# A change to a kernel

A Trainium2 kernel in raw Bass. Each change is traced through the code before it is run; then its result is given, and at the end why.

## The inputs

From the reference program:

~~~python
D_MODEL = 1024
BATCH = 1
SEQ = 256
DEPTH = 2
N_MIXERS = 2
SB_HEADS = 16
SB_HEAD_DIM = D_MODEL // SB_HEADS
Q_BLOCK = 128
RET_HEADS = 8
RET_QK_DIM = D_MODEL // RET_HEADS
RET_V_DIM = 2 * RET_QK_DIM
RET_CHUNK = 128
ROPE_BASE = 10000.0
N_EXPERTS = 16
N_GROUPS = 4
EXPERTS_PER_GROUP = N_EXPERTS // N_GROUPS
TOP_K = 2
D_EXPERT = D_MODEL // 2
N_SB = (DEPTH + 1) // 2
N_RET = DEPTH // 2
DEEPNORM_ALPHA = (2 * DEPTH) ** 0.25
DEEPNORM_BETA = (8 * DEPTH) ** -0.25
LN_EPS = 1e-5
DEPTH_2 = 1
SSM_WIDTH = D_MODEL // 2
SSM_GROUP = 16
SSM_GROUPS = SSM_WIDTH // SSM_GROUP
SSM_STATE = 64
DT_MIN = 1e-3
DT_MAX = 1e-1
ATTN_HEADS = 8
ATTN_KV_HEADS = 2
HEAD_DIM = 64
ATTN_WIDTH = ATTN_HEADS * HEAD_DIM
IDX_HEADS = 8
IDX_DIM = 32
TOPK_MAX = 256
ROPE_THETA = 10000.0
NEG_BIG = -1e30
PEER_HEADS = 8
PEER_KEYS = 128
PEER_EXPERTS = PEER_KEYS * PEER_KEYS
PEER_KEY_DIM = 128
PEER_TOPK = 16
PEER_CHUNK = 128
NORM_EPS = 1e-6
IN_WIDTH = sum(IN_SPLITS)
_drawn_inputs = setup_inputs
def setup_inputs(seed=0):
    out = dict(first_inputs(seed))
    for name, value in second_inputs(seed + 1).items():
        if name != "x":
            out[name + "_2"] = value
    return out
def setup_inputs(seed=0):
    import zlib
    import numpy as np
    out = dict(_drawn_inputs(seed))
    spreads = {}
    factors = {'ret_gn_g': 2.8,
     'a_re_2': 200.0,
     'norm_f_g_2': 22.945,
     'a_im_2': 30.376,
     'log_dt_2': 30.824,
     'b_re_2': 37.92,
     'b_im_2': 37.152,
     'c_re_2': 35.232,
     'c_im_2': 38.168}
    for name, (base, spread) in spreads.items():
        noise = np.random.default_rng([zlib.crc32(name.encode()), seed]).standard_normal(out[name].shape)
        drawn = base * np.exp(spread * noise) if base else spread * noise
        out[name] = __import__('jax').numpy.asarray(drawn.astype(out[name].dtype))
    for name, factor in factors.items():
        out[name] = (out[name] * factor).astype(out[name].dtype)
    return out
~~~

## The kernel

This version passes the check below. Parts that the changes do not touch are left out, as marked.

~~~python
from contextlib import ExitStack
import concourse.bass as bass
import numpy as np
from concourse import mybir
from concourse.alu_op_type import AluOpType as ALU
F32 = mybir.dt.float32
BF16 = mybir.dt.bfloat16
I32 = mybir.dt.int32
F32R = mybir.dt.float32r
U32 = mybir.dt.uint32
ACT = mybir.ActivationFunctionType
AX = mybir.AxisListType
P = 128
T = 256
TT = T // P
D = 1024
# ... lines 17 to 44 left out
MODS = 3 * KD
SPLIT_K = 2 * KD
# ... lines 47 to 53 left out
class Core:
    def __init__(self, nc, ctx, inputs):
# ... lines 56 to 59 left out
        self.bank = ctx.enter_context(nc.psum_tensor("bank", [P, 8, 512], F32))
        self.consts = self.sb("consts", [P, 7, P])
        self.ident = self.consts[:, 0, :]
        self.tri_neg = self.consts[:, 1, :]
        self.ones_neg = self.consts[:, 2, :]
        self.swap128 = self.consts[:, 3, :]
        self.swap64 = self.consts[:, 4, :]
        self.swap32 = self.consts[:, 5, :]
        self.iota = self.consts[:, 6, :]
# ... lines 69 to 103 left out
    K.fetched = max(K.fetched, upto)
def wait_chunk(pe, K, n):
    pe.wait_ge(K.landed[n % RING], 16 * (n // RING + 1))
def feature_product(pe, K, n, xT, bank0, slot=None, land=None):
# ... lines 108 to 116 left out
def token_product(pe, K, n, xT, banks, cols=COLS, kt=KD, start=True, stop=True):
    wait_chunk(pe, K, n)
    w = K.ring[:, n % RING, 0:kt * cols].rearrange("p (k c) -> p k c", k=kt)
    for tt in range(TT):
# ... lines 121 to 126 left out
    def __init__(self, K, scope, name, n0, x=None, x_done=False):
        split = lambda n, shape: scope.enter_context(K.nc.sbuf_tensor(f"{name}_{n}", [P] + shape, F32R))
        self.K, self.n0 = K, n0
# ... lines 130 to 180 left out
        for tt in range(TT):
# ... lines 182 to 207 left out
    K.hT = sb("hT", [P, KD, T])
    K.mod = sb("mod", [P, 3 * D])
    K.ring = sb("ring", [P, RING, CHUNK])
    K.c_row = sb("c_row", [P, D])
    K.mods, K.mod_bias = sb("mods", [P, 4, MODS]), sb("mod_bias", [P, 4, MODS])
    K.ln_cols, K.cols = sb("ln_cols", [P, 2, 4, KD]), sb("cols", [P, 2, KD])
    K.router, K.router_b = sb("router", [P, KD, EXPERTS]), sb("router_b", [P, EXPERTS])
def split_buffers(K, scope):
    K.halves = scope.enter_context(K.nc.sbuf_tensor("halves", [P, 2, KD * T], F32R))
    K.x_hi, K.x_lo = (K.halves[:, i, :].rearrange("p (k t) -> p k t", k=KD) for i in range(2))
class Modulations:
    def __init__(self, K, scope, name, blocks, slots):
        self.K, self.blocks, self.slots = K, blocks, slots
        self.ring = scope.enter_context(K.nc.sbuf_tensor(f"{name}_mod_ring", [P, slots, D], F32))
        self.junk = K.mod[:, D:2 * D].bitcast(BF16).rearrange("p (b k) -> p b k", b=2)
        self.landed = [K.sem(f"{name}_mod_in{i}") for i in range(slots)]
        self.used = K.sem(f"{name}_mod_used")
    def fetch(self, sp, first, last):
        for b in range(first, last):
            if b >= self.slots:
                sp.wait_ge(self.used, b - self.slots + 1)
            row, p = self.blocks[b]
            sp.dma_start(self.ring[:, b % self.slots, :], self.K.A["ada_t"][row, p]).then_inc(self.landed[b % self.slots], 16)
    def fold(self, dve, first, last):
        c_wide = self.K.bank[:, 6:8, :].rearrange("p b c -> p (b c)")
        for b in range(first, last):
            row, p = self.blocks[b]
            dve.wait_ge(self.landed[b % self.slots], 16 * (b // self.slots + 1))
            if b >= 2:
                dve.wait_ge(self.used, b - 1)
            dve.tensor_tensor_reduce(out=self.junk[:, b % 2, :], in0=self.ring[:, b % self.slots, :], in1=c_wide, scale=1.0, scalar=0.0,
                                     op0=ALU.mult, op1=ALU.add, accum_out=self.K.mods[:, row, p:p + 1]).then_inc(self.used, 1)
def norm_columns(dve, c, K, norm, row):
    c.do(dve.tensor_tensor(K.mods[:, row, 0:SPLIT_K], K.mods[:, row, 0:SPLIT_K], K.mod_bias[:, row, 0:SPLIT_K], ALU.add))
    shift, scale = (K.mods[:, row, i:SPLIT_K:2] for i in range(2))
    c.step(dve.tensor_tensor(K.cols[:, 0, :], K.ln_cols[:, 0, norm, :], scale, ALU.mult))
    c.do(dve.tensor_tensor(K.cols[:, 1, :], K.ln_cols[:, 1, norm, :], scale, ALU.mult))
    c.do(dve.tensor_tensor(K.cols[:, 1, :], K.cols[:, 1, :], shift, ALU.add))
class GateRow:
    def __init__(self, K, name, row, banks):
        self.K, self.row, self.banks = K, row, banks
        self.column, self.diagonal, self.made, self.taken = (
            K.sem(f"{name}_gate_{s}") for s in ("column", "diagonal", "made", "taken"))
        self.diag = K.mod[:, 0:D].rearrange("p (k f) -> p k f", k=KD)
    def vector(self, dve):
        gate = self.K.mods[:, self.row, SPLIT_K:MODS]
        dve.tensor_tensor(gate, gate, self.K.mod_bias[:, self.row, SPLIT_K:MODS], ALU.add).then_inc(self.column, 1)
    def scalar_diagonal(self, act, ks=range(KD)):
        act.wait_ge(self.column, 1)
        for k in ks:
            gate = self.K.mods[:, self.row, SPLIT_K + k:SPLIT_K + k + 1]
            act.activation(self.diag[:, k, :], self.K.ident, ACT.Copy, scale=gate).then_inc(self.diagonal, 1)
    def tensor(self, pe):
        pe.wait_ge(self.diagonal, KD)
        for i in range(2):
            pe.matmul(self.K.bank[:, self.banks + i, :], self.K.ones_neg, self.diag[:, 4 * i:4 * i + 4, :], start=True,
                      stop=True).then_inc(self.made, 1)
    def scalar_take(self, act):
        for i in range(2):
# ... lines 267 to 272 stand in the diff
        for k in range(KD):
            out = K.bank[:, (6 + k // 2) % 8, (k % 2) * T + tt * P:(k % 2) * T + (tt + 1) * P]
            last = pe.transpose(out, h[:, tt, k * P:(k + 1) * P], K.ident)
    last.then_inc(turned, 1)
def evacuate_turned(act, K, turned, evac):
    act.wait_ge(turned, 1)
    for b in range(4):
        act.activation(K.hT[:, 2 * b:2 * b + 2, :], K.bank[:, (6 + b) % 8, :].rearrange("p (k t) -> p k t", k=2),
                       ACT.Copy).then_inc(evac, 1)
def router_logits(pe, K, norm, tt):
    pe.wait_ge(norm.h_first, tt + 1)
    pe.wait_ge(norm.h_second, tt + 1)
    for k in range(KD):
        pe.matmul(K.bank[:, 0, tt * EXPERTS:(tt + 1) * EXPERTS], K.hT[:, k, tt * P:(tt + 1) * P], K.router[:, k, :],
                  start=(k == 0), stop=(k == KD - 1))
class LayerNorm:
    def __init__(self, K, scope, name, s, split=False, last=False, by_half=False):
        self.K, self.s, self.split, self.last, self.by_half = K, s, split, last, by_half
        sb = lambda n, shape: scope.enter_context(K.nc.sbuf_tensor(f"{name}_norm_{n}", shape, F32))
        self.stats, self.mv, self.std = sb("stats", [P, TT, 2, 6]), sb("mv", [P, TT, 2]), sb("std", [P, TT])
        self.eps = sb("eps", [P, 1])
# ... lines 294 to 300 stand in the diff
                last = pe.transpose(self.K.bank[:, 4 + 2 * tt + half, k % 4 * P:(k % 4 + 1) * P],
                                    self.K.x[:, tt, k * P:(k + 1) * P], self.K.ident)
            last.then_inc(self.turned, 1)
    def scalar_std(self, act, tt):
        act.wait_ge(self.var_ready, tt + 1)
        act.activation(self.std[:, tt:tt + 1], self.mv[:, tt, 1:2], ACT.Sqrt, bias=self.eps[:]).then_inc(self.std_ready, 1)
    def scalar_take(self, act, tt):
        K, mine = self.K, slice(tt * P, (tt + 1) * P)
        act.wait_ge(self.turned, 2 * tt + 1)
        for k in range(4):
            last = act.activation(K.hT[:, k, mine], K.bank[:, 4 + 2 * tt, k * P:(k + 1) * P], ACT.Identity,
                                  bias=K.cols[:, 1, k:k + 1], scale=K.cols[:, 0, k:k + 1])
        last.then_inc(self.h_first, 1)
        if self.split:
            act.wait_ge(self.y_made, 2 * TT)
            for half, ready in ((0, self.h_first), (1, self.h_second)):
                act.wait_ge(ready, tt + 1)
                ks = slice(4 * half, 4 * half + 4)
                act.activation(K.x_hi[:, ks, mine], K.hT[:, ks, mine], ACT.Copy).then_inc(self.x_high, 1)
    def start(self, dve):
        self.c = Chain(dve, self.chain)
        self.c.step(dve.memset(self.eps[:], LN_EPS))
    def vector_half(self, dve, n, tt, half):
        K, c, s, cols = self.K, self.c, self.s, slice(half * 512, (half + 1) * 512)
        dve.wait_ge(self.y_made, n + 1)
        c.do(dve.tensor_tensor(s[:, tt, cols], K.bank[:, 2 * (1 - half) + tt if self.by_half else 2 * tt + half, :], K.mod[:, 2 * D + half * 512:2 * D + (half + 1) * 512],
                               ALU.mult))
        c.do(dve.scalar_tensor_tensor(s[:, tt, cols], K.x[:, tt, cols], ALPHA, s[:, tt, cols], ALU.mult, ALU.add))
        c.do(dve.bn_stats(self.stats[:, tt, half, :], s[:, tt, cols]))
    def vector_var(self, dve, tt):
        dve.bn_aggr(self.mv[:, tt, :], self.stats[:, tt, :, :]).then_inc(self.var_ready, 1)
    def vector_norm(self, dve, tt):
        K, c, s = self.K, self.c, self.s
        dve.wait_ge(self.std_ready, tt + 1)
        c.do(dve.reciprocal(self.std[:, tt:tt + 1], self.std[:, tt:tt + 1]))
        for half in range(2):
            cols = slice(half * 512, (half + 1) * 512)
            dve.tensor_scalar(K.x[:, tt, cols], s[:, tt, cols], self.mv[:, tt, 0:1], self.std[:, tt:tt + 1], ALU.subtract,
                              ALU.mult).then_inc(self.x_ready, 1)
    def vector_take(self, dve, tt):
        K, c, mine = self.K, self.c, slice(tt * P, (tt + 1) * P)
        dve.wait_ge(self.turned, 2 * tt + 2)
        for k in range(4, KD):
            last = dve.tensor_scalar(K.hT[:, k, mine], K.bank[:, 5 + 2 * tt, (k - 4) * P:(k - 3) * P], K.cols[:, 0, k:k + 1],
                                     K.cols[:, 1, k:k + 1], ALU.mult, ALU.add)
        last.then_inc(self.h_second, 1)
        if self.split:
            for half in range(2):
                dve.wait_ge(self.x_high, 2 * tt + half + 1)
# ... lines 350 to 354 left out
def stick_breaking_stage(K):
# ... lines 356 to 359 left out
    with ExitStack() as stage:
# ... lines 361 to 372 left out
        with ExitStack() as scope, nc.Block() as block:
# ... lines 374 to 399 left out
            def _(pe):
                pe.wait_ge(K.loaded, 32)
                for k in range(KD):
                    for tt in range(TT):
                        out = K.bank[:, k // 2, (k % 2) * T + tt * P:(k % 2) * T + (tt + 1) * P]
                        pe.transpose(out, K.x[:, tt, k * P:(k + 1) * P], K.ident).then_inc(turned, 1)
# ... lines 406 to 454 left out
            def _(act):
                act.dma_start(K.consts[:], K.A["consts"]).then_inc(K.loaded, 16)
# ... lines 457 to 566 left out
                        act.activation(zabs[:, i % NB, :], zabs[:, i % NB, :], ACT.Exp, scale=-1.0).then_inc(soft, 1)
                        act.wait_ge(soft, 2 * i + 1)
                        act.activation(soft_b[:, i % NB, :], zabs[:, i % NB, :], ACT.Ln, bias=1.0).then_inc(soft, 1)
                    h = i - 1
                    if h >= 0:
                        act.wait_ge(s_made, h + 1)
                        if h >= NB:
                            act.wait_ge(o_made, h - NB + 1)
                        act.activation(a_b[:, h % NB, :], sbank(h), ACT.Exp).then_inc(a_made, 1)
            @block.gpsimd
            def _(pool):
                mask = dict(compare_op=ALU.is_gt, fill=0.0, base=0, pattern=[[0, 2], [1, P]], channel_multiplier=-1)
                for i in range(SB_HEADS + 1):
                    if i < SB_HEADS:
                        pool.wait_ge(sp_made, i + 1)
                        d = diagonal(sp_b[:, i % NB, :])
                        pool.affine_select(out=d, in_=d, **mask).then_inc(sp_masked, 1)
                    if i >= 1:
                        pool.wait_ge(a_made, i)
                        d = diagonal(a_b[:, (i - 1) % NB, :])
                        pool.affine_select(out=d, in_=d, **mask).then_inc(a_masked, 1)
        heads.close()
        n_out = START["sb_out"]
        with ExitStack() as scope, nc.Block() as block:
            s = scope.enter_context(nc.sbuf_tensor("sb_norm_s", [P, TT, D], F32))
            norm = LayerNorm(K, scope, "sb", s)
            gate = GateRow(K, "sb", 0, 4)
            chain = K.sem("sb_out_dve")
            @block.sync
            def _(sp):
                mods.fetch(sp, REST + mods.slots, len(FIRST_MODS))
                fetch_chunks(sp, K, next_start("sb_out") + RING)
            @block.tensor
            def _(pe):
                def product(tt, dh):
                    wait_chunk(pe, K, n_out + dh)
                    w = K.ring[:, (n_out + dh) % RING, :].rearrange("p (k c) -> p k c", k=KD)
                    for k in range(KD):
                        last = pe.matmul(K.bank[:, 2 * tt + dh, :], oT[:, k, tt * P:(tt + 1) * P], w[:, k, :],
                                         start=(k == 0), stop=(k == KD - 1))
                    last.then_inc(norm.y_made, 1)
                    if tt == TT - 1:
                        pe.wait_ge(norm.y_made, 2 * tt + dh + 1)
                        pe.sem_inc(K.chunk_used, 1)
                product(0, 0)
                gate.tensor(pe)
                product(0, 1)
                product(1, 0)
                norm.tensor_turn(pe, 0)
# ... lines 616 to 622 stand in the diff
                gate.scalar_diagonal(act)
                gate.scalar_take(act)
                for tt in range(TT):
                    norm.scalar_std(act, tt)
                    norm.scalar_take(act, tt)
            @block.vector
            def _(dve):
                c = Chain(dve, chain)
                dve.wait_ge(mods.used, REST)
                dve.wait_ge(K.small_loaded, 48)
                gate.vector(dve)
                norm_columns(dve, c, K, 0, 1)
                norm.start(dve)
                mods.fold(dve, REST, REST + 5)
                dve.wait_ge(gate.taken, 2)
                norm.vector_half(dve, 0, 0, 0)
                mods.fold(dve, REST + 5, REST + 8)
                norm.vector_half(dve, 1, 0, 1)
                norm.vector_var(dve, 0)
                norm.vector_norm(dve, 0)
                mods.fold(dve, REST + 8, len(FIRST_MODS))
                norm.vector_half(dve, 2, 1, 0)
                norm.vector_take(dve, 0)
                norm.vector_half(dve, 3, 1, 1)
                norm.vector_var(dve, 1)
                norm.vector_norm(dve, 1)
                norm.vector_take(dve, 1)
def moe_stage(K, layer):
    nc = K.nc
    name = f"moe{layer}"
    n0, n_end = START[name], next_start(name)
    s_ = lambda s: K.sem(f"{name}_{s}")
    exp_ready, exp_made, group_ready, ranks_made, weights_ready, flag_ready = (
        s_(s) for s in ("exp_ready", "exp_made", "group", "ranks", "weights", "flag"))
    silu_done, prod_done, hidden_done, chain, spread, copied = (
        s_(s) for s in ("silu", "prod", "hidden", "dve", "spread", "copied"))
    with ExitStack() as stage:
        sb = lambda n, s, dt=F32: stage.enter_context(nc.sbuf_tensor(f"{name}_{n}", s, dt))
        with ExitStack() as dense:
            w_room = dense.enter_context(nc.sbuf_tensor(f"{name}_w_room", [P, EXPERTS * T], F32))
        y_hi = sb("y_hi", [P, GROUPS, D], F32R)
        with ExitStack() as dense:
            room = dense.enter_context(nc.sbuf_tensor(f"{name}_room", [P, EXPERTS * T], F32))
        slots_lo = sb("slots_lo", [P, KD, GROUPS * P], F32R)
        slots_hi = sb("slots_hi", [P, KD, GROUPS * P], F32R)
        h_hi, h_lo = (K.halves[:, i, :].rearrange("p (t d) -> p t d", t=TT) for i in range(2))
        y_lo = K.halves[:].rearrange("p i c -> p (i c)").rearrange("p (g d) -> p g d", g=GROUPS)
        g_row, b_row = K.mod[:, D:2 * D], sb("b_row", [P, D])[:]
        norm = LayerNorm(K, stage, name, room[:, 2 * D:4 * D].rearrange("p (t d) -> p t d", t=TT), split=(layer == 0), last=(layer == 1))
        gate = GateRow(K, name, 2 * layer + 1, 2)
# ... lines 673 to 766 left out
        hi_done, lo_done, q_used, turned, hid_h, hid_l, taken = (
            s_(s) for s in ("hi", "lo", "q_used", "turned", "hid_h", "hid_l", "taken"))
# ... lines 769 to 775 left out
        def tensor_gathered(pe):
# ... lines 777 to 788 left out
            def spread_hot():
                pe.wait_ge(slots_l, KD)
                for g in range(GROUPS):
                    for tt in range(TT):
                        last = pe.transpose(K.bank[:, 4 + g // 2, (g % 2) * T + tt * P:(g % 2) * T + (tt + 1) * P],
                                            hot[:, tt, g, :].bitcast(F32), K.ident)
# ... lines 795 to 821 left out
            def turn_hidden(e):
                pe.wait_ge(hidden_done, e)
                for k in range(4):
                    last = pe.transpose(K.bank[:, 4, k * P:(k + 1) * P], hidden_s[:, k * P:(k + 1) * P], K.ident)
# ... lines 826 to 832 left out
                                             start=(first and r == 0 and q == 0),
                                             stop=(final and r == PER_GROUP - 1 and q == Q - 1))
                    return last
                pe.wait_ge(hid_l, e)
                quarters(c, product)
            def experts(i):
                for r in range(PER_GROUP):
                    e = number(i, r)
                    if r == 0 and i is not None:
                        down_product(chunk(i, -1, 2), PER_GROUP * i + (PER_GROUP - 1), 2)
                    if i is not None or r:
                        pe.wait_ge(silu_done, e)
                    up_product(i, r, 0)
                    if i is None and r == 0:
                        spread_hot()
                    if i is None and r == 1:
                        pe.wait_ge(copied, 1)
                        pe.wait_ge(slot_taken, 1)
                    if i is not None or r:
                        turn_hidden(e)
                    up_product(i, r, 1)
                    if i is None and r == 2:
                        gate.tensor(pe)
                    if r < PER_GROUP - 1 and (i is not None or r):
                        if r == 1 and i is not None:
                            pe.wait_ge(y_low, i + 1)
                        down_product(chunk(i, r, 2), e, (r - 1) % PER_GROUP)
            experts(None)
            for i in range(GROUPS - 1):
                experts(i)
            down_product((LAST_DOWN - 1, 0), EXPERTS - 1, PER_GROUP - 2)
            turn_hidden(EXPERTS)
            down_product((LAST_DOWN, 0), EXPERTS, PER_GROUP - 1)
            pe.wait_ge(gate.taken, 2)
            def scatter(tt, dh, groups):
                for g in groups:
                    for n, half in enumerate((y_hi, y_lo)):
                        last = pe.matmul(K.bank[:, 2 * tt + dh, :], hotT[:, g, tt * P:(tt + 1) * P],
                                         half[:, g, dh * 512:(dh + 1) * 512], start=(g == 0 and n == 0),
                                         stop=(g == GROUPS - 1 and n == 1))
                if g == GROUPS - 1:
                    last.then_inc(norm.y_made, 1)
            for dh in range(2):
                scatter(0, dh, range(GROUPS - 1))
            pe.wait_ge(y_low, GROUPS)
            for dh in range(2):
                scatter(0, dh, (GROUPS - 1,))
            for dh in range(2):
# ... lines 881 to 887 stand in the diff
                for q in range(Q):
                    if q == 0:
                        act.wait_ge(K.landed[at % RING], 16 * (at // RING + 1) if isinstance(c[1], int) else
                                    16 * (3 * PER_GROUP // RING) * c[2] + 16 * (at // RING + 1))
                    act.wait_ge(q_used, Q * c[1] + (Q * c[0] + q + 1))
                    act.activation(w_hi[:, q, :], K.ring[:, at % RING, q * CHUNK // Q:(q + 1) * CHUNK // Q],
                                   ACT.Copy).then_inc(hi_done, 1)
                    if after and q in after:
                        after[q]()
            def of(i, r, m):
                return chunk(i, r, m) + (i,)
            def hidden_high(e):
                act.wait_ge(turned, e)
                act.activation(hid_hi[:], K.bank[:, 4, :], ACT.Copy).then_inc(hid_h, 1)
            def silu_gate(i, r, e):
                c = chunk(i, r, 0)
                act.wait_ge(q_used, Q * c[1] + (Q * c[0] + 2 * Q))
                if i is not None or r:
                    act.wait_ge(hidden_done, e)
                act.activation(gated_s[:], K.bank[:, 0, :], ACT.Silu).then_inc(silu_done, 1)
            def take(g, done):
                act.wait_ge(q_used, done)
                out = y_hi[:, g, :] if isinstance(g, int) else y_hi[:, bass.ds(g, 1), :].rearrange("p o d -> p (o d)")
                act.activation(out, K.bank[:, 6:8, :].rearrange("p b c -> p (b c)"), ACT.Copy).then_inc(taken, 1)
            for k in range(KD):
                act.wait_ge(gathered, k + 1)
                act.activation(slots_hi[:, k, :], K.bank[:, 2 + k % 6, :], ACT.Copy).then_inc(slots_h, 1)
            def take_hot():
                act.wait_ge(made, 1)
                act.activation(hotT[:].rearrange("p g t -> p (g t)"), K.bank[:, 4:6, :].rearrange("p b c -> p (b c)"),
                               ACT.Copy).then_inc(copied, 1)
            def experts(i):
                for r in range(PER_GROUP):
                    e = number(i, r)
                    if r == 0 and i is not None:
                        high(of(i, -1, 2))
                    if r == 0 and i is None:
                        pass
                    elif r == 1 and i is not None:
                        high(of(i, r, 0), {1: lambda: take(i, Q * 3 * PER_GROUP * i + Q * (3 * PER_GROUP + 3))})
                    elif r == 2 and i is None:
                        high(of(i, r, 0), {q: lambda q=q: gate.scalar_diagonal(act, (2 * q, 2 * q + 1)) for q in range(Q)})
                    elif r == 3 and i is None:
                        high(of(i, r, 0), {0: lambda: gate.scalar_take(act)})
                    else:
                        high(of(i, r, 0))
                    after = {2: lambda: silu_gate(i, r, e)}
                    if i is not None or r:
# ... lines 936 to 947 left out
        def vector_gathered(dve, c_):
# ... lines 949 to 966 left out
            def take_low(g):
                dve.wait_ge(taken, g + 1)
# ... lines 969 to 1017 left out
        def tensor_dense(pe):
# ... lines 1019 to 1028 left out
            gate.tensor(pe)
            pe.wait_ge(gate.taken, 2)
            pe.wait_ge(weights_ready, 1)
            for tt in range(TT):
                last = pe.transpose(K.bank[:, 1, tt * P:(tt + 1) * P], comb[:, tt, :], K.ident)
# ... lines 1034 to 1067 left out
        def scalar_dense(act):
# ... lines 1069 to 1074 left out
            gate.scalar_diagonal(act)
            gate.scalar_take(act)
# ... lines 1077 to 1085 left out
        def vector_dense(dve, c):
# ... lines 1087 to 1101 left out
            combine(dve, c)
            dve.wait_ge(made, 1)
            dve.tensor_tensor(diag[:], K.bank[:, 1, 0:T].unsqueeze(1).to_broadcast([P, EXPERTS, T]),
                              K.ident[:, 0:EXPERTS].unsqueeze(2).to_broadcast([P, EXPERTS, T]),
                              ALU.mult).then_inc(wide_ready, 1)
            make_hidden(0, 0, n0 + 2)
            make_hidden(1, 1, n0 + 4)
            with dve.Fori(0, LOOPS) as i:
                for r in range(2):
                    make_hidden(2 * i + (2 + r), r, 6 * i + (n0 + 7 + 3 * r))
        with nc.Block() as block:
            @block.sync
            def _(sp):
                affine_rows(sp, K, 2 * layer, g_row, b_row, rows_in)
                LOOPS = (n_end - n0 - RING) // RING
                assert K.fetched == n0 + RING and (n_end - n0) % RING == 0
                with sp.Fori(0, LOOPS) as i:
                    for j in range(RING):
                        slot = (n0 + j) % RING
                        sp.wait_ge(K.chunk_used, RING * i + (n0 + j + 1))
                        sp.dma_start(K.ring[:, slot, :], K.A["stream"][RING * i + (n0 + RING + j)]).then_inc(K.landed[slot], 16)
                K.fetched = n_end
                fetch_chunks(sp, K, n_end + RING)
                if norm.last:
                    sp.dma_start(K.c_row[:], K.A["norm1_g"].to_broadcast([P, D])).then_inc(gain_in, 16)
                    sp.wait_ge(x_made, 8)
                    affine_rows(sp, K, 2 * layer + 1, g_row, b_row, rows_in)
            @block.gpsimd
            def _(pool):
                pool.wait_ge(rows_in, 32)
                pool.wait_ge(calm, 1)
                pieces = [(tt, slice(c, c + 256)) for tt in range(TT) for c in range(0, D, 256)]
                for tt, cols in pieces:
                    pool.tensor_tensor(K.x[:, tt, cols], K.x[:, tt, cols], g_row[:, cols], ALU.mult).then_inc(scaled, 1)
                for n, (tt, cols) in enumerate(pieces):
                    pool.wait_ge(scaled, n + 1)
                    pool.tensor_tensor(K.x[:, tt, cols], K.x[:, tt, cols], b_row[:, cols], ALU.add).then_inc(x_made, 1)
            @block.tensor
            def _(pe):
                for tt in range(TT):
                    for k in range(KD):
                        last = pe.transpose(K.bank[:, 4 + 2 * tt + k // 4, k % 4 * P:(k % 4 + 1) * P],
                                            K.hT[:, k, tt * P:(tt + 1) * P], K.ident)
                        if k % 4 == 3:
                            last.then_inc(h_turned, 1)
                pe.wait_ge(group_ready, 1)
                pe.matmul(K.bank[:, 1, 0:GROUPS], K.tri_neg, group[:, 0, :], start=True, stop=False)
                pe.matmul(K.bank[:, 1, 0:GROUPS], K.ones_neg, group[:, 1, :], start=False, stop=True)
# ... lines 1150 to 1155 stand in the diff
                    tensor_gathered(pe)
# ... lines 1157 to 1162 stand in the diff
                        for k in range(4 * half, 4 * half + 4):
                            last = pe.transpose(K.bank[:, 4 + n, k % 4 * P:(k % 4 + 1) * P], hn[:, tt, k * P:(k + 1) * P], K.ident)
                        last.then_inc(hn_turned, 1)
            @block.scalar
            def _(act):
                def first_high(quarters):
                    for q in quarters:
                        act.activation(w_hi[:, q, :], K.ring[:, n0 % RING, q * CHUNK // Q:(q + 1) * CHUNK // Q],
                                       ACT.Copy).then_inc(hi_done, 1)
                act.activation(gated_s[:, 0:1], K.ident[:, 0:1], ACT.Exp)
                act.wait_ge(exp_ready, 1)
                act.activation(ex[:], pr[:], ACT.Exp).then_inc(exp_made, 1)
                for n in range(4):
                    act.wait_ge(h_turned, n + 1)
                    act.activation(h_hi[:, n // 2, n % 2 * 512:(n % 2 + 1) * 512], K.bank[:, 4 + n, :], ACT.Copy).then_inc(h_high, 1)
                act.wait_ge(exp_ready, 2)
                act.activation(col[:, 5, :], col[:, 4, :], ACT.Exp).then_inc(exp_made, 1)
                act.wait_ge(K.landed[n0 % RING], 16 * (n0 // RING + 1))
                first_high((0, 1, 2, 3))
                act.wait_ge(flag_ready, 1)
                fits = act.value_load(flag[0:1, 0:1])
                with act.If(fits):
                    scalar_gathered(act)
                with act.Else():
                    scalar_dense(act)
                for tt in range(TT):
                    norm.scalar_std(act, tt)
                    if not norm.last:
                        norm.scalar_take(act, tt)
                if norm.last:
                    for tt in range(TT):
                        act.wait_ge(x_added, tt + 1)
                        act.activation(norm.s[:, tt, :], K.x[:, tt, :], ACT.Square, accum_out=ss[:, tt:tt + 1]).then_inc(squared, 1)
                        act.wait_ge(squared, 2 * tt + 1)
                        act.activation(ss[:, tt:tt + 1], ss[:, tt:tt + 1], ACT.Sqrt, scale=1.0 / D, bias=rms_eps[:]).then_inc(squared, 1)
                    for n in range(2 * TT):
                        tt, half = n // 2, n % 2
                        act.wait_ge(hn_turned, n + 1)
                        act.activation(K.hT[:, 4 * half:4 * half + 4, tt * P:(tt + 1) * P],
                                       K.bank[:, 4 + n, :].rearrange("p (k t) -> p k t", k=4), ACT.Copy).then_inc(hn_taken, 1)
            @block.vector
            def _(dve):
                c = Chain(dve, chain)
                gate.vector(dve)
                route(dve, c)
                fits = dve.value_load(flag[0:1, 0:1])
                steps = c.n
                with dve.If(fits):
                    vector_gathered(dve, c)
# ... lines 1212 to 1220 left out
                dve.wait_ge(gate.taken, 2)
# ... lines 1222 to 1254 left out
def retention_stage(K):
# ... lines 1256 to 1265 left out
    with ExitStack() as stage:
# ... lines 1267 to 1281 left out
        norm = LayerNorm(K, stage, "ret", qkT[:, 0:KD, :].rearrange("p (t k) c -> p t (k c)", t=TT), by_half=True)
        gate = GateRow(K, "ret", 2, 4)
# ... lines 1284 to 1298 left out
        with nc.Block() as block:
# ... lines 1300 to 1317 left out
            def _(pe):
# ... lines 1319 to 1341 left out
                def turn_pair(p):
                    for h in (2 * p, 2 * p + 1):
                        pe.wait_ge(out_ready, h + 1)
                        if p:
                            pe.wait_ge(x_low, h - 1)
                        else:
                            pe.wait_ge(o_copied, RET_HEADS)
                        for half in range(2):
                            for tt in range(TT):
                                last = pe.transpose(K.bank[:, 4 + h % 2, half * T + tt * P:half * T + (tt + 1) * P],
                                                    o[:, tt, h, half * P:(half + 1) * P], K.ident)
                        last.then_inc(turned, 1)
                for j in range(4):
                    if j == 3:
                        pe.wait_ge(act_done, 1)
                        pe.wait_ge(dve_done, 1)
                    products.feature_product(pe, n0 + j, banks_of(j))
                    if j >= 1:
                        swap(2 * (j - 1))
                        swap(2 * (j - 1) + 1)
                for j in range(4, 12):
                    evacuated = 2 if j == 4 else j - 1
                    pe.wait_ge(act_done, evacuated)
                    pe.wait_ge(dve_done, min(evacuated, 8))
                    for i, h in enumerate(heads_of(j)):
                        scores(h)
                        products.token_quarter(pe, n0 + j, i, [source(j, tt) for tt in range(TT)])
                        values(h)
                    for q in range(len(heads_of(j)), products.Q):
                        products.token_quarter(pe, n0 + j, q, [source(j, tt) for tt in range(TT)])
                        if q == 2 and pair_of(j) is not None:
                            turn_pair(pair_of(j))
                    products.retire(pe, n0 + j)
                    if j == 4:
                        swap(6)
                        swap(7)
                for j in range(12, CH):
                    dh, part = divmod(j - 12, 2)
                    if part == 0:
                        pe.wait_ge(act_done, 11 + dh)
                    for q in range(products.Q):
                        if q % 2 == 0:
                            pe.wait_ge(x_low, 4 * part + q + 2)
                        products.token_quarter(pe, n0 + j, q, [K.bank[:, 2 * (1 - dh) + tt, :] for tt in range(TT)],
                                               (x_hi, x_lo), part * KD, start=(part == 0), stop=(part == 1))
                        if q == 2 and pair_of(j) is not None:
                            turn_pair(pair_of(j))
                        if q == 0 and j == 14:
                            gate.tensor(pe)
# ... lines 1391 to 1400 stand in the diff
                    act.wait_ge(o_made, h + 1)
                    act.activation(o[:, :, h, :], K.bank[:, 5, :].rearrange("p (t e) -> p t e", t=TT),
                                   ACT.Copy).then_inc(o_copied, 1)
                def deviations(group):
                    act.wait_ge(var_ready, group + 1)
                    hs = slice(4 * group, 4 * group + 4)
                    act.activation(std[:, hs, :], mv[:, hs, :, 1], ACT.Sqrt, bias=eps[:]).then_inc(std_ready, 1)
                def high_pair(p):
                    for h in (2 * p, 2 * p + 1):
                        act.wait_ge(turned, h + 1)
                        act.activation(x_hi[:, 2 * h:2 * h + 2, :], K.bank[:, 4 + h % 2, :].rearrange("p (k t) -> p k t", k=2),
                                       ACT.Copy).then_inc(x_high, 1)
                products.high(act, n0, True)
                act.wait_ge(turns_ready, 1)
                act.activation(trig, trig, ACT.Sin, scale=TWO_PI).then_inc(trig_ready, 1)
                for j in range(CH):
                    if j == FROM:
                        act.wait_ge(rotated, 8)
                        act.activation(K.bank[:, 6:8, :].rearrange("p b c -> p (b c)"), K.c_row[:], ACT.Copy).then_inc(wide, 1)
                    if j == 13:
                        gate.scalar_diagonal(act)
                    if j == 15:
                        gate.scalar_take(act)
                    for q in range(products.Q):
                        if j + 1 < CH:
                            products.high_quarter(act, n0 + j + 1, q, j + 1 < 4)
                        if q < len(heads_of(j)):
                            copy_values(heads_of(j)[q])
                        if q == 2 and pair_of(j) is not None:
                            high_pair(pair_of(j))
                        if (j, q) in ((7, 2), (9, 1)):
                            deviations((j - 7) // 2)
                    if j < 12:
                        act.wait_ge(K.chunk_used, n0 + j + 1)
                    if j < 4:
                        act.activation(qkT[:, 4 * j:4 * j + 2, :], source(j, 0).rearrange("p (c t) -> p c t", c=2),
                                       ACT.Copy, scale=1.0 if j < 2 else P ** -0.5).then_inc(act_done, 1)
                    elif j < 8:
                        act.activation(v[:, 2 * (j - 4):2 * (j - 3), 0, :], source(j, 0).rearrange("p (h e) -> p h e", h=2),
                                       ACT.Copy).then_inc(act_done, 1)
                    elif j < 12:
                        if j >= 10:
                            act.wait_ge(out_ready, 2 * (j - 9))
                        for i in range(TT):
                            last = act.activation(opened[:, j % 2, i, :], source(j, i), ACT.Silu)
                        last.then_inc(act_done, 1)
                for tt in range(TT):
                    norm.scalar_std(act, tt)
                for tt in range(TT):
                    norm.scalar_take(act, tt)
            @block.vector
            def _(dve):
# ... lines 1453 to 1512 left out
                for j in range(CH):
# ... lines 1514 to 1537 left out
                    if j == 12:
                        gate.vector(dve)
# ... lines 1540 to 1556 left out
                dve.wait_ge(gate.taken, 2)
# ... lines 1558 to 1566 left out
def rms_norm_turn_stage(K, name, gain, before=None, load=None, room=None, out=None):
# ... lines 1568 to 1619 left out
        self.K = K
# ... lines 1621 to 1658 left out
def second_mixer_stage(K, S, queries):
# ... lines 1660 to 1701 left out
    with nc.Block() as block:
# ... lines 1703 to 1744 left out
        def _(pe):
# ... lines 1746 to 1857 left out
            def turn(n):
# ... lines 1859 to 1864 left out
                for h in range(2):
                    for kt in range(tt + 1):
                        m = h * (tt + 1) + kt
                        last = pe.transpose(K.bank[:, 4 + n % 2, m * P:(m + 1) * P], lg[:, n % 2, h, kt * P:(kt + 1) * P], K.ident)
# ... lines 1869 to 1931 left out
            def turn_mixed(tt):
                for half in range(2):
                    pe.wait_ge(m_ready, 2 * tt + half + 1)
                    for k in range(4 * half, 4 * half + 4):
                        last = pe.transpose(K.bank[:, 4 + 2 * tt + half, k % 4 * P:(k % 4 + 1) * P],
                                            gates[:, 0, tt, k * P:(k + 1) * P], K.ident)
# ... lines 1938 to 1947 left out
            def turn_normed(tt):
                for half in range(2):
                    pe.wait_ge(hn_ready, 2 * tt + half + 1)
                    for k in range(4 * half, 4 * half + 4):
                        last = pe.transpose(K.bank[:, 4 + 2 * tt + half, k % 4 * P:(k % 4 + 1) * P], hn[:, tt, k * P:(k + 1) * P],
                                            K.ident)
# ... lines 1954 to 2366 left out
TOP = 16
# ... lines 2368 to 2371 left out
        self.K = K
# ... lines 2373 to 2384 left out
class ExpertKeys:
    HALVES = 3
    def __init__(self, K, stage, route):
        nc, self.K_A = K.nc, K.A
        self.H = stage.enter_context(nc.sbuf_tensor("H", [P, PK, T], F32))
        self.sel = stage.enter_context(nc.sbuf_tensor("sel", [P, 3, TT, P], F32))
        with ExitStack() as later:
            row = lambda n, w=D, dt=F32R: later.enter_context(nc.sbuf_tensor(f"peer_{n}", [P, w], dt))
# ... lines 2393 to 2484 left out
def peer_stage(K, first, scores, scores_scope, h_hi, h_lo, h_scope, over, stage, route, out):
# ... lines 2486 to 2512 left out
    turned, selT_done, a_ready, b_ready, g_made, g_used, taken, ones_made = (
        s_(s) for s in ("turned", "selT", "a_ready", "b_ready", "g_made", "g_used", "taken", "ones"))
# ... lines 2515 to 2525 left out
    with nc.Block() as block:
# ... lines 2527 to 2556 left out
        def _(pe):
# ... lines 2558 to 2579 left out
            for r in range(3):
                pe.wait_ge(exp_done, TT + 1)
                for tt in range(TT):
                    last = pe.transpose(K.bank[:, 5 + r, tt * P:(tt + 1) * P], sel[:, r, tt, :], K.ident)
            last.then_inc(turned, 1)
            with pe.Fori(0, EARLY // (2 * U_SLOTS)) as g:
                for r in range(2 * U_SLOTS):
                    n = g * (2 * U_SLOTS) + (EARLY + r)
                    tile(n, r % U_SLOTS, taken, g * (2 * U_SLOTS) + (r + 1))
                    unit(g * (2 * U_SLOTS) + r, r % 2)
            for r in range(EARLY // (2 * U_SLOTS) * 2 * U_SLOTS, PK - EARLY):
                tile(EARLY + r, r % U_SLOTS, taken, r + 1)
# ... lines 2592 to 2630 left out
        def _(act):
# ... lines 2632 to 2673 left out
            act.wait_ge(taken, U_SLOTS + (PK - EARLY))
# ... lines 2675 to 2687 left out
        def _(dve):
# ... lines 2689 to 2691 left out
            for tt in range(TT):
# ... lines 2693 to 2703 left out
                gate = sel[:, 2, tt, :].rearrange("p (h k) -> p h k", k=TOP)
                dve.tensor_tensor(gate, best[:], wide(best[:, :, 0]), ALU.subtract).then_inc(exp_ready, 1)
# ... lines 2706 to 2720 left out
            for tt in range(TT):
                gate = sel[:, 2, tt, :].rearrange("p (h k) -> p h k", k=TOP)
                dve.wait_ge(exp_done, tt + 1)
                c.do(dve.tensor_reduce(col[:, tt, :], gate, AX.X, ALU.add))
                c.do(dve.reciprocal(col[:, tt, :], col[:, tt, :]))
                c.do(dve.tensor_tensor(gate, gate, wide(col[:, tt, :]), ALU.mult))
# ... lines 2727 to 2729 left out
            dve.sem_inc(taken, U_SLOTS)
# ... lines 2731 to 2744 left out
            def gate_h(m, b):
                at = slice(QT * m, QT * m + QT) if isinstance(m, int) else bass.ds(QT * m, QT)
                dve.wait_ge(g_made, m + 1)
                dve.wait_ge(taken, m + (1 + U_SLOTS))
                h = H[:, :, at]
                dve.tensor_tensor(h, h, K.bank[:, 3 + b, :].rearrange("p (q i) -> p i q", q=QT), ALU.mult).then_inc(g_used, 1)
            def gate_tile(n, i):
# ... lines 2752 to 2754 left out
                dve.tensor_tensor(h, h, K.bank[:, i, 0:T], ALU.mult).then_inc(taken, 1)
# ... lines 2756 to 2803 left out
        K = Core(nc, ctx, inputs)
# ... lines 2805 to 2842 left out
def _modulation_blocks(w):
    shift, scale, gate = (w[:, i * D:(i + 1) * D].reshape(4, KD, P, -1) for i in range(3))
    pairs = np.stack([shift, scale], 2).reshape(4, 2 * KD, P, -1)
    return np.concatenate([pairs, gate], 1)
def _experts(gate, up, down):
    parts = []
    for e in range(EXPERTS):
        parts += [_chunks(gate[e]), _chunks(up[e])]
# ... lines 2851 to 2870 left out
    before = np.exp((n + 1.0 + P - 1.0 - m) * lg)
    return np.concatenate([own, before], 2).astype(np.float32)
def layout(a):
# ... lines 2874 to 2900 left out
    out = {
# ... lines 2902 to 2909 left out
        "consts": np.stack([eye, tri, -np.ones((P, P), np.float32), _swap(128), _swap(64), _swap(32),
# ... lines 2911 to 2945 left out
~~~

## The check

Each version is built for the chip and then run in the instruction-level simulator with its race detector on. The run must end, and the outputs must be finite and agree with the reference within bounds. A version can fail by a data race, a semaphore race, a deadlock, NaN or inf, wrong values, a read of memory that it has not written, or a refusal by the build. The simulator fills memory that was never written with NaN and refuses most reads of bytes that still belong to an earlier tile.

## Change 1, to the kernel above

~~~diff
--- before.py
+++ after.py
@@ -267,6 +267,9 @@
             act.wait_ge(self.made, i + 1)
             act.activation(self.K.mod[:, 2 * D + i * 512:2 * D + (i + 1) * 512], self.K.bank[:, self.banks + i, :], ACT.Copy,
                            scale=-1.0).then_inc(self.taken, 1)
+def occupy(pe, K, bank, times):
+    for _ in range(times):
+        pe.matmul(K.bank[:, bank, :], K.ident, K.consts[:, 0:4, :], start=True, stop=True)
 def turn_tokens(pe, K, h, h_ready, turned):
     for tt in range(TT):
         pe.wait_ge(h_ready, tt + 1)
@@ -294,7 +297,8 @@
         self.y_made, self.chain, self.var_ready, self.std_ready, self.x_ready, self.turned = (
             K.sem(f"{name}_norm_{n}") for n in ("y_made", "dve", "var", "std", "x_ready", "turned"))
         self.h_first, self.h_second, self.x_high = (K.sem(f"{name}_norm_{n}") for n in ("h_first", "h_second", "x_high"))
-    def tensor_turn(self, pe, tt):
+    def tensor_turn(self, pe, tt, occupied=0):
+        occupy(pe, self.K, 4 + 2 * tt, occupied)
         for half in range(2):
             pe.wait_ge(self.x_ready, 2 * tt + half + 1)
             for k in range(4 * half, 4 * half + 4):
@@ -616,7 +620,8 @@
                 product(1, 1)
                 pe.wait_ge(K.small_loaded, 48)
                 router_logits(pe, K, norm, 0)
-                norm.tensor_turn(pe, 1)
+                norm.tensor_turn(pe, 1, 1)
+                occupy(pe, K, 1, 1)
                 router_logits(pe, K, norm, 1)
             @block.scalar
             def _(act):
@@ -881,7 +886,7 @@
                 scatter(1, dh, range(GROUPS))
             if not norm.last:
                 for tt in range(TT):
-                    norm.tensor_turn(pe, tt)
+                    norm.tensor_turn(pe, tt, 6 * tt)
         def scalar_gathered(act):
             def high(c, after=None):
                 at = n0 + c[0]
@@ -1150,6 +1155,7 @@
                 pe.matmul(K.bank[:, 2, 0:GROUPS], K.tri_neg, group[:, 1, :], start=True, stop=True)
                 pe.matmul(K.bank[:, 3, 0:GROUPS], K.ones_neg, group[:, 0, :], start=True, stop=False)
                 pe.matmul(K.bank[:, 3, 0:GROUPS], K.ones_neg, group[:, 1, :], start=False, stop=True).then_inc(ranks_made, 1)
+                occupy(pe, K, 0, 4)
                 pe.wait_ge(flag_ready, 1)
                 fits = pe.value_load(flag[0:1, 0:1])
                 with pe.If(fits):
@@ -1157,6 +1163,7 @@
                 with pe.Else():
                     tensor_dense(pe)
                 if norm.last:
+                    occupy(pe, K, 4, 10)
                     for n in range(2 * TT):
                         tt, half = n // 2, n % 2
                         pe.wait_ge(hn_ready, n + 1)
@@ -1391,10 +1398,11 @@
                     products.retire(pe, n0 + j)
                     if part:
                         pe.sem_inc(norm.y_made, TT)
-                for tt in range(TT):
-                    norm.tensor_turn(pe, tt)
-                for tt in range(TT):
-                    router_logits(pe, K, norm, tt)
+                norm.tensor_turn(pe, 0, 5)
+                norm.tensor_turn(pe, 1)
+                router_logits(pe, K, norm, 0)
+                occupy(pe, K, 1, 1)
+                router_logits(pe, K, norm, 1)
             @block.scalar
             def _(act):
                 def copy_values(h):
~~~

### Trace

1. Hunks in order.
 - A new helper `occupy` writes all 512 columns of one PSUM bank, `times` times. It reads `K.ident` and `K.consts[:, 0:4, :]`, and it has no wait and no increment.
 - `tensor_turn` gains `occupied` and first writes bank `4 + 2 * tt`, ahead of its `x_ready` wait.
 - sb_out block: one write to bank 6 before `tensor_turn(1)`, then one to bank 1 before `router_logits(1)`.
 - `tensor_gathered`: six writes to bank 6 at tt=1.
 - moe PE block: four writes to bank 0 before the `flag_ready` wait.
 - moe PE block, `norm.last`: ten writes to bank 4 before the hn transposes.
 - Retention: five writes to bank 4 before `tensor_turn(0)`, the loops unrolled, and one write to bank 1 between the two logits calls.

2. Operands of `occupy`. Stationary is [128,128] F32, moving is [128,4,128], 512 columns, and the output is [128,512] F32, exactly one 2 KiB bank. `gate.tensor` has the same shape with `self.diag[:, 4 * i:4 * i + 4, :]`. The bytes come from `act.dma_start(K.consts[:], K.A["consts"]).then_inc(K.loaded, 16)`, one DMA over all seven planes, and the PE executed `pe.wait_ge(K.loaded, 32)` in the first block, before any of these sites. No printed line rewrites `consts`. Legal and written.

3. Accumulation bits. `start=True` clears the written-bits over the whole bank on the quadrants that the output touches, as the Trainium skill's PSUM page states, so a group open in the same bank and quadrants would lose its sum. Each site must therefore have no open group in its bank. Banks 6, 1, 0 and 4 are checked below; each next use begins with a transpose or a start=True matmul. The logits share bank 0, but no `occupy` stands between the two `router_logits` calls on bank 0; the one there goes to bank 1.

4. sb_out, bank 6. Does `mods.fold` still read `K.bank[:, 6:8, :]`? The last fold, `mods.fold(dve, REST + 8, len(FIRST_MODS))`, stands before `norm.vector_take(dve, 0)` on the VectorE queue. The PE has just run `router_logits(pe, K, norm, 0)`, which executes `pe.wait_ge(norm.h_second, 1)`. That increment rides on the last instruction of `vector_take(0)`. The VectorE queue is strict FIFO, so the folds are behind it. The next readers of bank 6, `scalar_take(1)`, wait for `turned` 3, from the transposes that follow. Ordered.

5. sb_out, bank 1. It holds product(0, 1), read by `norm.vector_half(dve, 1, 0, 1)`. The dependent chain runs bn_stats, var, `std_ready`, `vector_norm(0)`, `x_ready`, the turn, then `h_second`. The PE has also waited for `x_ready` 4 in `tensor_turn(1)`. Both are after the read. The logits go to bank 0, untouched by this write.

6. moe gathered, bank 6 at tt=1. ACT reads banks 6:8 in `take`, and the low half follows it with `dve.wait_ge(taken, g + 1)`. The PE ran `pe.wait_ge(y_low, GROUPS)` before the last scatter. The increments of `y_low` are in lines left out, but y_lo itself is the scatter's operand, so the wait must cover the last take_low. After that the scatters use banks 0 to 3 and turn(0) uses banks 4 and 5. No printed reader of bank 6 remains.

7. moe, bank 0. It holds router logits when the block begins. The PE has passed `pe.wait_ge(group_ready, 1)`, and `group` is derived from the logits. The body of `route` is left out, so a later reread of bank 0 cannot be excluded on the page; the printed lines show ACT working from `pr[:]`, an SBUF copy. ACT reads banks 4 to 7 at this point, and VectorE is due to read the rank results in banks 1 to 3. The `ranks_made` increment stays on the bank 3 matmul. No conflict shown.

8. moe last, bank 4, ten writes. Previous users are `turn_hidden(EXPERTS)` and `hidden_high`. The last `down_product` has `pe.wait_ge(hid_l, e)` with e = EXPERTS; the low half needs the high half, so both readers are behind it. The next reader waits for `hn_turned`, after the PE's own transposes. The dense branch's bank use is left out. Nothing printed fails.

9. Retention, bank 4, five writes. `GateRow(K, "ret", 2, 4)` places the gate row in banks 4 and 5. With dh, part = divmod(j - 12, 2) and dh in 0..1, the last j is 15. At j=14, q=0, `gate.tensor(pe)` writes banks 4 and 5. ACT reads bank 4 at its j=15: `if j == 15: gate.scalar_take(act)`, giving `taken` 1, then 2. Which PE wait follows that read and precedes `occupy(pe, self.K, 4, 5)`?
 - j=14, q=1..3: `token_quarter` needs high quarters of chunk n0+14, made by ACT at j=13.
 - j=15: part is 1, so there is no `act_done` wait. The `x_low` waits (6 at q=0, 8 at q=2) were already met at j=13. The high quarters of n0+15 are issued by ACT at j=14, ahead of `scalar_take`.
 - After q=3: `products.retire`, `pe.sem_inc(norm.y_made, TT)`, and straight into `occupy`.
 Nothing ACT does at j=15 or later is awaited there. The body of `retire` is left out, but nothing printed passes it `gate.taken`.

10. Was this closed before the change? Yes: `tensor_turn(0)` began with `pe.wait_ge(self.x_ready, 1)`, and VectorE executes `dve.wait_ge(gate.taken, 2)` before the half that leads to `x_ready`. The new matmuls stand in front of that wait, so the order through VectorE no longer covers them. In moe the PE has its own `pe.wait_ge(gate.taken, 2)`, and in sb_out turn(0) has no occupation; only retention is exposed.

11. Could engine order help? `made` orders the PE before ACT, not ACT's read before a later PE write. The two engines are independent, and the skill's PSUM page says the hardware does not arbitrate a TensorE write against a ScalarE read of one bank and quadrant. If ACT is late, `K.mod[:, 2 * D:2 * D + 512]` takes constants instead of the gate. In usual timing ACT reads during j=15's products and the numbers would be right, yet no semaphore guarantees it.

12. Retention, bank 1. `tensor_turn(1)` has waited for `x_ready` 4, after the last `vector_half`, and the bank 0 logits are untouched. Closed.

13. Weighing. The sb_out and moe sites are closed by printed waits, with small doubt at `route`. The retention bank 4 write is unordered with the read in `gate.scalar_take`. The race detector should report that first; no deadlock or build refusal is in sight. Expected: a data race on PSUM bank 4 between TensorE and ScalarE.

Verdict before the run: it fails with a data race (chance of passing: 8 in 100).

### Result

The version failed with a data race.

~~~text
PsumBankConflict: PSUM bank conflict (core 0): PE WRITE(bank) and the earlier Activation READ(bank) both use PSUM bank 4, partitions 0-31, and nothing orders them: the earlier instruction is Activation instruction #538 and engine PE is only synchronized with Activation instructions through #537.
Prior Instruction I-7051 : ACT Activation wait:S[ret_gate_made]>=1 out=[dt.float32@mod_set+2048:[[3072, 128], [1, 512]]] in=[dt.float32@bank_set+2048:[[4096, 128], [1, 512]], 0, -1, 0] func=ActivationFunctionType.Copy  update:S[ret_gate_taken]++1
Current Instruction I-6783 :  PE Matmult out=[dt.float32@bank_set+2048:[[4096, 128], [1, 512]]] in=[dt.float32@consts_set:[[896, 128], [1, 512]], dt.float32@consts_set:[[896, 128], [1, 128]]] start_tensor_calc=True stop_tensor_calc=True tile_size=(128, 128) tile_position=(0, 0) 
~~~

## Trying a fix

Steps 9 and 10 found this fault. Activation I-7051 is the bank 4 read in `scalar_take`, waiting on `ret_gate_made` and incrementing `ret_gate_taken`; PE I-6783 is `occupy`'s write from `consts`. The read is Activation #538, while PE is synchronized only through #537.

~~~diff
--- before.py
+++ after.py
@@ -1399,4 +1399,5 @@
                     if part:
                         pe.sem_inc(norm.y_made, TT)
+                pe.wait_ge(gate.taken, 2)
                 norm.tensor_turn(pe, 0, 5)
                 norm.tensor_turn(pe, 1)
~~~

`gate.taken` reaches 2 only after ACT has read banks 4 and 5, so all five writes follow the read. ACT needs only `made` from j=14 and queue work already fed by then, so no deadlock is in sight. The `x_low` waits cover the earlier pair reads of bank 4. What remains is a second fault hidden later, above all the ten bank 4 writes in the last moe block, whose dense branch is left out. Chance of passing: 88 in 100.

The patched version passed the check.

The run confirms that the wait orders all five bank 4 writes behind ACT's copies; the patched version was not run on a chip. The patch cures the fault and keeps every `occupy` call. It orders a little more than the fault needs: the writes touch only bank 4, which is the first copy, so a wait for `gate.taken` 1 would cover it, while a wait for 2 also awaits the bank 5 copy. That the `x_low` waits cover the earlier pair reads rests on left-out increments. The other printed sites showed no fault, though no run tested a hunk alone.

## Why change 1 failed

The rule that decides the case is in the message, and the Trainium skill's PSUM page agrees: the hardware does not arbitrate a TensorE write against a ScalarE read of one bank and quadrant. Before the change, the first transpose into the bank stood behind `pe.wait_ge(self.x_ready, 2 * tt + half + 1)`, and VectorE's `dve.wait_ge(gate.taken, 2)` likely led to that, though the lines after it are left out.

If the two overlap, a chip raises `PSUM_COLLISION` and the read mostly returns wrong data; if the write comes first, the copy takes constants (not run).

The trace in hindsight. Step 9 decided it, by going through the printed PE waits after `gate.tensor(pe)`; step 10 gave the lost cover through `x_ready`. Step 3 speaks of one `occupy` between the two `router_logits` calls where sb_out has two, on banks 6 and 1; neither is bank 0. Steps 6 to 10 and 12 rested partly on left-out lines: the `y_low` increments, `route`, the low half of `hidden`, the bodies of `token_quarter` and `retire`, and the VectorE tail of retention. The patched version keeps all the `occupy` calls and passed, so for the simulator the doubts about `route` and the later bank use close as far as the run exercised them; which branch it took is not shown.

To carry over. When a PSUM write is put in front of an existing semaphore wait, check whether that wait was what ordered another engine's earlier read or write of the bank. If it was, the new write needs another bank or quadrant, or some other wait before it that is satisfied only after that access has completed, directly or through another engine.
